# A change to a kernel

A Trainium2 kernel in raw Bass. Each change is traced through the code before it is run; then its result is given, and at the end why.

## The inputs

From the reference program:

~~~python
D_MODEL = 1024
BATCH = 1
SEQ = 256
DEPTH = 2
N_MIXERS = 3
D_PLE = 256
NORM_EPS = 1e-6
Q_BLOCK = 128
NEG_INF = -1e30
MLA_HEADS = 16
MLA_Q_RANK = 384
MLA_KV_RANK = 256
MLA_NOPE = 64
MLA_ROPE = 32
MLA_V = 64
ROPE_THETA = 10000.0
DIL_PATTERNS = ((128, 1), (512, 4), (2048, 16))
DIL_GROUPS = len(DIL_PATTERNS)
DIL_HEADS = 16
DIL_HEAD_DIM = 64
REL_BUCKETS = 32
REL_MAX_DIST = 2048
FOX_HEADS = 16
FOX_HEAD_DIM = 64
D_FF = -(-8 * D_MODEL // (3 * 256)) * 256
HEAD_DIM = 64
N_MIX_HEADS = D_MODEL // HEAD_DIM
CONV_WIDTH = D_MODEL // 4
CONV_GROUPS = CONV_WIDTH // HEAD_DIM
RET_HEADS = (N_MIX_HEADS - CONV_GROUPS) // 2
MOBA_HEADS = N_MIX_HEADS - CONV_GROUPS - RET_HEADS
RET_WIDTH = RET_HEADS * HEAD_DIM
MOBA_WIDTH = MOBA_HEADS * HEAD_DIM
IN_COLS = 4 * RET_WIDTH + 3 * MOBA_WIDTH + 3 * CONV_WIDTH
CONV_K = 3
RET_CHUNK = 128
MOBA_BLOCK = 256
MOBA_TOPK = 3
MOBA_Q_CHUNK = 16
REL_MAX_DIST_2 = 128
ROPE_BASE = 10000.0
DN_ALPHA = (2.0 * DEPTH) ** 0.25
def setup_inputs(seed=0):
    out = dict(first_inputs(seed))
    for name, value in second_inputs(seed + 1).items():
        if name != "x":
            out[name + "_2"] = value
    return out
def setup_inputs(seed=0):
    import zlib
    import numpy as np
    out = dict(_drawn_inputs(seed))
    spreads = {}
    factors = {'rel_bias_2': 4.709}
    for name, (base, spread) in spreads.items():
        noise = np.random.default_rng([zlib.crc32(name.encode()), seed]).standard_normal(out[name].shape)
        drawn = base * np.exp(spread * noise) if base else spread * noise
        out[name] = jnp.asarray(drawn.astype(out[name].dtype))
    for name, factor in factors.items():
        out[name] = (out[name] * factor).astype(out[name].dtype)
    return out
~~~

## The kernel

This version passes the check below. Parts that the changes do not touch are left out, as marked.

~~~python
from contextlib import ExitStack, contextmanager
import math
import numpy as np
import concourse.bass as bass
from concourse import mybir
F32 = mybir.dt.float32
F32R = mybir.dt.float32r
I32 = mybir.dt.int32
BF16 = mybir.dt.bfloat16
ALU = mybir.AluOpType
ACT = mybir.ActivationFunctionType
AX = mybir.AxisListType
P = 128
SEQ = 256
# ... lines 15 to 19 left out
BANK = 512
W = 2048
SLOTS = 3
# ... lines 23 to 25 left out
MLA_GROUP = 4
MLA_STEPS = 16 // MLA_GROUP
DIL = ((128, 1), (512, 4), (2048, 16))
NG = len(DIL)
PAIRS = 8
HD = 64
RH = 6
RW = RH * HD
BUCKETS = 32
CAUSAL_W = P + 2 * P
SPAN = 3 * P
# ... lines 37 to 39 left out
MLA_WIDTHS = (3 * MLA_GROUP * MLA_HD, 2 * MLA_GROUP * NOPE, 2 * MLA_GROUP * MLA_V)
# ... lines 41 to 45 left out
STAGES = (
    ("w_mla_a", 1, (W, W, W)),
    ("w_mla_heads", MLA_STEPS, MLA_WIDTHS),
    ("w_tail0", TAIL1 // 3, (W, W, W)),
    ("w_dil", PAIRS, DIL_WIDTHS),
# ... lines 51 to 59 left out
C_TAIL0 = C_MLA + MLA_STEPS * 3
C_DIL = C_TAIL0 + TAIL1
C_TAIL1 = C_DIL + PAIRS * 6
# ... lines 63 to 81 left out
FFN_AT = (3, 5, 4, 4)
# ... lines 83 to 100 left out
def build(nc, x, pT, positions, inv_freq, gain_fm, shift_fm, gain_rows, onehot, rel_table, rel_table_2, causal, decay,
# ... lines 102 to 106 left out
    with ctx:
        def sb(name, shape, dt=F32, at=ctx):
            return at.enter_context(nc.sbuf_tensor(name, shape, dt))
        def sem(name):
            return ctx.enter_context(nc.semaphore(name))
# ... lines 112 to 123 left out
        ident = sb("ident", [P, P])
# ... lines 125 to 129 left out
        rcos = sb("rcos", [P, TB, HD // 2])
        rsin = sb("rsin", [P, TB, HD // 2])
        pos_i = sb("pos_i", [P, TB], I32)
        pos_f = sb("pos_f", [P, TB])
        inv_f = sb("inv_f", [P, ROPE // 2])
        cos_p = sb("cos_p", [P, TB, ROPE // 2])
        sin_p = sb("sin_p", [P, TB, ROPE // 2])
        stat = sb("stat", [P, 2 * TB])
        bn6 = sb("bn6", [P, TB, 2, 6])
        mv = sb("mv", [P, TB, 2])
        var = sb("var", [P, 2 * RH])
        rstd = sb("rstd", [P, 2 * RH])
        newton = sb("newton", [P, 2 * RH])
        nhalf = sb("nhalf", [P, 8])
        mean12 = sb("mean12", [P, 2 * RH])
# ... lines 145 to 150 stand in the diff
            ht_hi = sb("ht_hi", [P, FT, SEQ], F32R, part)
            ht_lo = sb("ht_lo", [P, FT, SEQ], F32R, part)
            rb_ffn = sb("rb_ffn", [P, SEQ], F32, part)
        with ExitStack() as part:
            oneh = sb("oneh", [BUCKETS + 1, NG + 1, SPAN], F32, part)
            table = sb("table", [BUCKETS + 1, heads_all], F32, part)
            brow = sb("brow", [16, NG + 1, SPAN], F32, part)
            p_raw = sb("p_raw", [P, 2, 2, SEQ], F32, part)
            ang = sb("ang", [P, 3, TB, ROPE // 2], F32, part)
            a_rows = sb("a_rows", [P, TB, MLA_A], F32, part)
            k_rot = sb("k_rot", [P, TB, ROPE], F32, part)
            rtmp = sb("rtmp", [P, 4, TB, MLA_GROUP, ROPE // 2], F32, part)
            q_rows = sb("q_rows", [P, TB, MLA_GROUP, MLA_HD], F32, part)
            k_rows = sb("k_rows", [P, TB, MLA_GROUP, MLA_HD], F32, part)
            v_next = sb("v_next", [P, TB, MLA_GROUP, MLA_V], F32, part)
            v_rows = sb("v_rows", [P, TB, MLA_GROUP, MLA_V], F32, part)
            qT = sb("qT", [MLA_HD, MLA_GROUP, SEQ], F32, part)
# ... lines 168 to 173 stand in the diff
            dbias = sb("dbias", [P, 2, 2, 3 * NG * P], F32, part)
# ... lines 175 to 180 stand in the diff
            sc2 = sb("sc2", [P, RH, CAUSAL_W], F32, part)
            dec = sb("dec", [P, RH, CAUSAL_W], F32, part)
            mqk = sb("mqk", [P, RH // 2, 2, SEQ], F32, part)
            mvr = sb("mvr", [P, TB, RH, HD], F32, part)
            cv = sb("cv", [P, 3, 2, SEQ], F32, part)
            mbias = sb("mbias", [P, RH, CAUSAL_W], F32, part)
        probT2 = mbias[:, :, :].rearrange("p h k -> p (h k)").rearrange("p (j q) -> p j q", q=P)
        def by_head(a, k):
            return a.rearrange("p (h k) -> p h k", k=k)
        psum = ctx.enter_context(nc.psum_tensor("psum", [P, 8, BANK], F32))
        flat = psum[:, :, :].rearrange("p b n -> p (b n)")
        logits = psum[:, 2:2 + RH, 0:CAUSAL_W]
        near, far = slice(0, P), slice(P, CAUSAL_W)
        probs_turned = flat[:, 8 * BANK - RH * CAUSAL_W:]
        def y_rows(y, tb):
            return flat[:, y_at(*y)[tb] * BANK:y_at(*y)[tb] * BANK + D]
# ... lines 197 to 234 left out
        p_hi_ready = sem("p_hi_ready")
        p_ready = sem("p_ready")
        a_copied = sem("a_copied")
        ang_ready = sem("ang_ready")
        sincos = sem("sincos")
        q_copied = sem("q_copied")
        heads_copied = sem("heads_copied")
        roped = sem("roped")
        qk_turned = sem("qk_turned")
        q_ready = sem("q_ready")
        k_ready = sem("k_ready")
# ... lines 246 to 252 stand in the diff
        o_hi = sem("o_hi")
        ot_ready = sem("ot_ready")
        dqk_copied = sem("dqk_copied")
        d_copied = sem("d_copied")
# ... lines 257 to 263 stand in the diff
        d_hi = sem("d_hi")
        d_ready = sem("d_ready")
        ret_copied = sem("ret_copied")
        mqk_copied = sem("mqk_copied")
        mv_copied = sem("mv_copied")
        cv_copied = sem("cv_copied")
        ret_roped = sem("ret_roped")
        ret_turned = sem("ret_turned")
        rqk_ready = sem("rqk_ready")
        ret_scored = sem("ret_scored")
        ret_decayed = sem("ret_decayed")
# ... lines 275 to 285 left out
        dve_step = sem("dve_step")
# ... lines 287 to 291 left out
        def _(sp):
            def load_x(tb):
                sp.dma_start(h[:, tb, :], x[tb * P:(tb + 1) * P, :]).then_inc(x_in[tb], 16)
            def stream(name, at, u, i, per, first):
                c = at + u
                width = STAGE_WIDTHS[name][u]
                off = sum(STAGE_WIDTHS[name][:u])
                if c >= SLOTS:
                    sp.wait_ge(lo_split, c - SLOTS + 1 + per * i)
                src = weights[name][first, :, off:off + width]
                sp.dma_start(raw[:, c % SLOTS, 0:width], src).then_inc(landed[c % SLOTS], 16)
            stream("w_mla_a", 0, 0, 0, 3, 0)
            load_x(0)
            sp.dma_start(ident[:, :], identity).then_inc(ident_in, 16)
# ... lines 306 to 310 left out
            for dst, src in ((inv_f[:, :], inv_freq), (pos_i[:, :], positions), (mask[:, :], causal),
                             (fconv[:, :, :, :], ffn_conv), (mconv[:, :, :, :], mix_conv),
                             (rcos[:, :, :], ret_cos), (rsin[:, :, :], ret_sin)):
                sp.dma_start(dst, src).then_inc(const_in, 16)
# ... lines 315 to 338 left out
        def _(pool):
# ... lines 340 to 346 left out
            for name, n, widths in STAGES:
                per = len(widths)
                if n > 1:
                    with pool.Fori(0, n) as i:
                        for u, width in enumerate(widths):
                            lo_part(at, u, per, i, width)
                else:
                    for u, width in enumerate(widths):
# ... lines 355 to 363 left out
        def _(pe):
            def mm(dst, lhsT, rhs, start, stop):
                return nc.tensor.matmul(dst, lhsT, rhs, start=start, stop=stop)
            def split_x(dst, x_hi, x_lo, hi, lo, start, stop):
                mm(dst, x_hi, hi, start, False)
                mm(dst, x_hi, lo, False, False)
                return mm(dst, x_lo, hi, False, stop)
            def split_w(dst, hi, lo, x_hi, x_lo, start, stop):
                mm(dst, hi, x_hi, start, False)
                mm(dst, hi, x_lo, False, False)
                return mm(dst, lo, x_hi, False, stop)
# ... lines 375 to 383 left out
            def rows_product(c, cols, kts, lhs, banks, first, last, more=0, t=None):
                hi, lo = chunk(c, cols, more)
                for tb in range(TB):
                    tok = slice(tb * P, (tb + 1) * P)
                    for j, kt in enumerate(kts):
                        arrive(t, tb, kt)
                        ins = split_x(banks[tb], lhs[0][:, kt, tok], lhs[1][:, kt, tok], hi[:, j, :], lo[:, j, :],
                                      first and j == 0, last and j == len(kts) - 1)
                ins.then_inc(chunk_used, 1)
            def begin(t, src, ready, c, cols, part):
                turn_block(t, src, ready, 0)
                first = chunk(c, cols)
                part(0, *first, 0)
                turn_block(t, src, ready, 1)
                second = chunk(c + 1, cols)
                part(1, *second, 0)
                part(0, *first, 1).then_inc(chunk_used, 1)
                part(1, *second, 1).then_inc(chunk_used, 1)
            def tiles_product(c, bank, more=0, t=None):
                hi, lo = chunk(c, 2 * P, more)
                for half in range(2):
                    f = slice(half * P, (half + 1) * P)
                    for kt in range(KT):
# ... lines 407 to 409 left out
                        ins = split_w(psum[:, bank, half * SEQ:(half + 1) * SEQ], hi[:, kt, f], lo[:, kt, f],
# ... lines 411 to 419 left out
            def wide_block(tb, m, hi, lo, n, lhs, at, down):
                tok = slice(tb * P, (tb + 1) * P)
                dst = [psum[:, at[tb] + nb, :] for nb in range(2)]
                col = [slice(nb * BANK, (nb + 1) * BANK) for nb in range(2)]
                for j in range(2):
# ... lines 425 to 427 left out
                    for nb in range(2):
                        mm(dst[nb], a_hi, hi[:, j, col[nb]], start, False)
                    for nb in range(2):
                        mm(dst[nb], a_hi, lo[:, j, col[nb]], False, False)
                    for nb in range(2):
                        ins = mm(dst[nb], a_lo, hi[:, j, col[nb]], False, stop)
                return ins
            def wide_end(c, n, lhs, at, down=False, ready=lambda k: None):
                parts = []
                for m in (n - 2, n - 1):
                    hi, lo = chunk(c + m, D)
                    ready(m - (n - 2))
                    parts.append((m, hi, lo))
                    ins = wide_block(0, m, hi, lo, n, lhs, at, down)
                ins.then_inc(y0_ready, 1)
                for m, hi, lo in parts:
                    wide_block(1, m, hi, lo, n, lhs, at, down).then_inc(chunk_used, 1)
            def turn_block(t, src, ready, tb):
                ready(tb)
                for b, bank, kts in turn_parts(t, tb):
                    for n, kt in enumerate(kts):
                        ins = nc.tensor.transpose(psum[:, bank, n * P:(n + 1) * P], src[:, tb, kt * P:(kt + 1) * P], ident[:, :])
                    ins.then_inc(turned, 1)
            def turn(t, src, ready):
                for tb in range(TB):
                    turn_block(t, src, ready, tb)
            def block_ready(t):
                return lambda tb: pe.wait_ge(rows_ready, rows_of(t) + tb + 1)
            def turn_r(count, t):
                pe.wait_ge(r_ready, count)
                for tb in range(TB):
                    ins = mm(psum[:, R_AT[t], tb * P:(tb + 1) * P], rstd[:, tb:tb + 1].to_broadcast([P, P]), ident[:, :], True, True)
# ... lines 460 to 503 left out
            for half in range(2):
                rows_product(half, BANK, range(4 * half, 4 * half + 4), xt,
                             [psum[:, 0, :], psum[:, 2, :]], half == 0, half == 1, 0, T_MLA)
            rows_product(2, MLA_A - BANK, range(KT), xt,
                         [psum[:, 1, 0:MLA_A - BANK], psum[:, 3, 0:MLA_A - BANK]], True, True)
            turn(T_MLA_C, a_rows, lambda tb: pe.wait_ge(a_copied, TB))
            gq, gk = MLA_GROUP * MLA_HD, MLA_GROUP * NOPE
# ... lines 511 to 513 left out
                if t is not None:
                    arrive(t, 1, 4)
                kv = (xt_hi[:, 3:5, :], xt_lo[:, 3:5, :])
                rows_product(c + 1, gk, range(2), kv, [psum[:, 5, 0:gk], psum[:, 5, gk:2 * gk]], True, True, more)
                rows_product(c + 2, gk, range(2), kv, [psum[:, 6, 0:gk], psum[:, 6, gk:2 * gk]], True, True, more)
            def mla_turn(step):
                pe.wait_ge(roped, step + 1)
                pe.wait_ge(heads_copied, step + 1)
                for n, qk in enumerate((q_rows, k_rows)):
                    for hh in range(MLA_GROUP):
                        for tb in range(TB):
# ... lines 525 to 544 stand in the diff
                    rows = slice(64 * (hh % 2), 64 * (hh % 2) + 64)
                    off = (hh // 2) * SEQ
                    far = MLA_GROUP + 2 * hh
                    mm(psum[rows, 7, off:off + P], v_rows[:, 0, hh, :], probT0[:, hh, :], True, True)
                    mm(psum[rows, 7, off + P:off + SEQ], v_rows[:, 0, hh, :], probT0[:, far, :], True, False)
                    ins = mm(psum[rows, 7, off + P:off + SEQ], v_rows[:, 1, hh, :], probT0[:, far + 1, :], False, True)
                ins.then_inc(o_summed, 1)
            mla_gemm(0, 0, T_MLA_C)
            pe.wait_ge(bias_src_in, 48)
            for g in range(NG + 1):
                n = 16 if g < NG else RH
                ins = mm(psum[0:n, BIAS_AT[g], 0:SPAN], table[:, 16 * g:16 * g + n], oneh[:, g, :], True, True)
# ... lines 557 to 563 stand in the diff
            mla_sum(0, lambda: None)
            with pe.Fori(0, MLA_STEPS - 2) as i:
                mla_scores(i + 1)
                mla_gemm(2, 3 * i)
                mla_probs(i + 1)
                mla_turn(i + 2)
                mla_sum(i + 1, lambda: pe.wait_ge(ot_ready, i + 1))
            last = MLA_STEPS - 1
            mla_scores(last)
            for m in range(2):
                pe.wait_ge(ot_ready, m + 1)
# ... lines 575 to 583 left out
            def d_tiles(u, pair0, more, first=False, t=None):
                if u == 2:
                    pe.wait_ge(dqk_copied, NG * (pair0 + more) + 1)
                elif not first:
                    pe.wait_ge(dqk_copied, NG * (pair0 + more))
                tiles_product(C_DIL + 6 * pair0 + u, u % 2, 6 * more, t)
            def d_values(n, pair0, more, first=False):
                if n == 0 and not first:
                    pe.wait_ge(d_copied, pair0 + more)
                kts = (range(0, 3), range(3, 6), range(6, 8))[n]
                rows_product(C_DIL + 6 * pair0 + 3 + n, 3 * P, kts, xt, [psum[:, 3, 0:3 * P], psum[:, 4, 0:3 * P]],
                             n == 0, n == 2, 6 * more)
            def d_scores(pair, par, hh):
                if hh == 0:
                    pe.wait_ge(dqk_copied, NG * (pair + 1))
                else:
                    pe.wait_ge(d_pt, 2 * pair + 1)
                rows = slice(64 * hh, 64 * hh + 64)
                for g in range(NG):
                    q, k = dqk[rows, par, g, 0, :], dqk[rows, par, g, 1, :]
                    mm(psum[:, 5, g * P:(g + 1) * P], q[:, 0:P], k[:, 0:P], True, True)
# ... lines 605 to 611 stand in the diff
                ins.then_inc(d_turned, 1)
            def d_values_sum(pair, par, first=False):
                pe.wait_ge(d_pt, 2 * pair + 2)
# ... lines 615 to 620 stand in the diff
                        mm(psum[rows, 2, 0:P], dv[:, par, 0, g, hh, :], probT1[:, hh, g, :], g == 0, g == NG - 1)
                for g in range(NG):
                    for kb in range(2):
                        for hh in range(2):
                            rows = slice(64 * hh, 64 * hh + 64)
                            ins = mm(psum[rows, 2, P:SEQ], dv[:, par, kb, g, hh, :], probT1[:, hh, NG + 2 * g + kb, :],
                                     g == 0 and kb == 0, g == NG - 1 and kb == 1)
                ins.then_inc(d_summed, 1)
            def d_step(i0, par, more, first=False):
                pair = i0 + more
                d_scores(pair, par, 0)
# ... lines 632 to 638 left out
                d_values_sum(pair, par, first)
# ... lines 640 to 649 left out
            with pe.Fori(0, PAIRS // 2 - 1) as i:
                for u in range(2):
                    d_step(1 + u, 1 - u, 2 * i)
            last = PAIRS - 1
            d_scores(last, 1, 0)
            pe.wait_ge(d_ready, 2)
            pe.wait_ge(d_copied, PAIRS)
# ... lines 657 to 666 left out
            for l in (2, 3):
# ... lines 668 to 670 left out
                def mix_part(half, hi, lo, tb):
                    arrive(t, tb, 4 * half)
                    tok = slice(tb * P, (tb + 1) * P)
# ... lines 674 to 678 left out
                begin(t, (h, t1)[n], block_ready(t), c, BANK, mix_part)
                for b in range(1, 3):
                    if b == 2:
                        pe.wait_ge(ret_copied, 3 * n + 1)
                    for half in range(2):
                        rows_product(c + 2 * b + half, BANK, range(4 * half, 4 * half + 4), xt,
# ... lines 685 to 688 left out
                for b, kts in enumerate((range(0, 3), range(3, 6), range(6, 8))):
# ... lines 690 to 693 left out
                for f in range(RH):
                    for tb in range(TB):
                        off = f * SEQ + tb * P
                        ins = nc.tensor.transpose(flat[:, off:off + P], ret[:, tb, f * P:(f + 1) * P], ident[:, :])
                ins.then_inc(ret_turned, 1)
                pe.wait_ge(mqk_copied, n + 1)
                for hh in (1, 2, 3, 4, 5, 0):
                    if hh == 0:
                        pe.wait_ge(rqk_ready, n + 1)
                    rows = slice(64 * (hh % 2), 64 * (hh % 2) + 64)
                    q, k = mqk[rows, hh // 2, 0, :], mqk[rows, hh // 2, 1, :]
                    mm(logits[:, hh, near], q[:, 0:P], k[:, 0:P], True, True)
                    ins = mm(logits[:, hh, far], q[:, P:SEQ], k, True, True)
# ... lines 707 to 709 left out
                for hh in range(RH):
                    rows = slice(64 * (hh % 2), 64 * (hh % 2) + 64)
                    q, k = rqk[rows, hh // 2, :], rqk[rows, 3 + hh // 2, :]
                    mm(logits[:, hh, near], k[:, P:SEQ], q[:, P:SEQ], True, True)
                    ins = mm(logits[:, hh, far], k[:, 0:P], q, True, True)
# ... lines 715 to 718 left out
                for hh in range(RH):
                    o = slice(hh * HD, (hh + 1) * HD)
                    v = [ret[:, tb, 2 * RW + hh * HD:2 * RW + (hh + 1) * HD] for tb in range(TB)]
                    mm(psum[:, 0, o], dec[:, hh, far][:, 0:P], v[0], True, True)
                    mm(psum[:, 2, o], dec[:, hh, far][:, P:SEQ], v[0], True, False)
                    ins = mm(psum[:, 2, o], dec[:, hh, near], v[1], False, True)
                ins.then_inc(ret_summed, 1)
                pe.wait_ge(m_probs, n + 1)
                for j in range(3 * RH):
                    ins = nc.tensor.transpose(probs_turned[:, j * P:(j + 1) * P], sc2[:, j // 3, (j % 3) * P:(j % 3 + 1) * P], ident[:, :])
# ... lines 729 to 732 left out
                for hh in range(RH):
                    rows = slice(64 * (hh % 2), 64 * (hh % 2) + 64)
                    off = 4 * BANK + (hh // 2) * SEQ
                    mm(flat[rows, off:off + P], mvr[:, 0, hh, :], probT2[:, 3 * hh, :], True, True)
                    mm(flat[rows, off + P:off + SEQ], mvr[:, 0, hh, :], probT2[:, 3 * hh + 1, :], True, False)
                    ins = mm(flat[rows, off + P:off + SEQ], mvr[:, 1, hh, :], probT2[:, 3 * hh + 2, :], False, True)
# ... lines 739 to 750 left out
        def _(act):
# ... lines 752 to 761 left out
            def turn_hi_block(t, dst, tb):
                tok = slice(tb * P, (tb + 1) * P)
                for b, at, kts in turn_parts(t, tb):
# ... lines 765 to 768 left out
                    for n, kt in enumerate(kts):
                        src = psum[:, at, n * P:(n + 1) * P]
                        if t in SHIFTED:
                            ins = nc.scalar.activation(staged[:, n * P:(n + 1) * P], src, ACT.Identity,
                                                       scale=table_of(gains, GAINED + SHIFTED, t, kt),
                                                       bias=table_of(shifts, SHIFTED, t, kt))
                        elif t in GAINED:
                            ins = nc.scalar.activation(dst[:, kt, tok], src, ACT.Copy,
# ... lines 777 to 784 left out
            def squares(tb, src, col):
                nc.scalar.activation(unused[tb], src, ACT.Square, accum_out=stat[:, col:col + 1]).then_inc(squared, 1)
# ... lines 787 to 800 left out
            def load_gain(row, slot):
                act.dma_start(gbuf[:, slot, :], gain_rows[row:row + 1, :].to_broadcast([P, D])).then_inc(g_in[slot], 16)
# ... lines 803 to 828 left out
            def ple(l, t):
# ... lines 830 to 833 left out
                for tb in range(TB):
                    nc.scalar.activation(t1[:, tb, :], flat[:, 2 * tb * BANK:(2 * tb + 2) * BANK],
# ... lines 836 to 856 left out
            for tb in range(TB):
                nc.scalar.activation(a_rows[:, tb, :], flat[:, 2 * tb * BANK:2 * tb * BANK + MLA_A], ACT.Copy,
                                     scale=rstd[:, tb:tb + 1]).then_inc(a_copied, 1)
            act.wait_ge(a_copied, TB)
            for tb in range(TB):
                nc.scalar.activation(unused[tb][:, 0:MLA_Q], a_rows[:, tb, 0:MLA_Q], ACT.Square, accum_out=stat[:, tb:tb + 1])
                nc.scalar.activation(unused[tb][:, MLA_Q:MLA_Q + MLA_KV], a_rows[:, tb, MLA_Q:MLA_Q + MLA_KV],
                                     ACT.Square, accum_out=stat[:, TB + tb:TB + tb + 1]).then_inc(squared, 1)
            turn_hi(T_MLA_C, xt_hi)
            gq, gk = MLA_GROUP * MLA_HD, MLA_GROUP * NOPE
# ... lines 867 to 890 left out
                ahead(c + 1, more, turns)
            def mla_qT(step):
                act.wait_ge(qk_turned, step + 1)
                nc.scalar.activation(qT[:, :, :].rearrange("p h t -> p (h t)"), flat[0:MLA_HD, 3 * BANK:5 * BANK],
                                     ACT.Copy).then_inc(q_ready, 1)
            def mla_exp(step):
                for qb in range(2):
                    act.wait_ge(maxed, 2 * step + qb + 1)
                    for hh in range(MLA_GROUP):
                        part = (slice(hh * P, (hh + 1) * P) if qb == 0
# ... lines 901 to 914 stand in the diff
                act.wait_ge(bias_made, 1)
                for g in range(NG + 1):
                    n = 16 if g < NG else RH
                    ins = nc.scalar.activation(brow[0:n, g, :], psum[0:n, BIAS_AT[g], 0:SPAN], ACT.Copy)
                ins.then_inc(brow_out, 1)
            mla_heads(0, 0, 0, lambda: act.wait_ge(ra_ready, 1), bias_copy)
            mla_qT(0)
            ahead(C_MLA + 2)
            act.wait_ge(brow_out, 1)
            for g in range(NG + 1):
# ... lines 925 to 931 left out
            with act.Fori(0, MLA_STEPS - 2) as i:
# ... lines 933 to 937 left out
            last = MLA_STEPS - 1
# ... lines 939 to 955 left out
            def load_dbias(pair, slot):
                of_head = bias_tiles[0:NG * 16, :, :].rearrange("(g r) q k -> r q g k", g=NG)
                for hh in range(2):
                    src = of_head[pair * 2 + hh]
                    act.dma_start(dbias[:, slot, hh, 0:3 * P].rearrange("p (g k) -> p g k", g=NG),
                                  src[:, :, P:]).then_inc(dbias_in[slot], 16)
                    act.dma_start(dbias[:, slot, hh, 3 * P:].rearrange("p (g k) -> p g k", g=NG),
                                  src).then_inc(dbias_in[slot], 16)
            def d_chunk(u, pair0, more, turns):
                ahead(C_DIL + 6 * pair0 + u, 6 * more, turns)
            def d_copy(par, pair0, more):
                act.wait_ge(chunk_used, C_DIL + 6 * pair0 + 6 + 6 * more)
                for tb in range(TB):
                    ins = nc.scalar.activation(dv[:, par, tb].rearrange("p g h d -> p (g h d)"), psum[:, 3 + tb, 0:3 * P],
                                               ACT.Copy, scale=rstd[:, tb:tb + 1])
                ins.then_inc(d_copied, 1)
            def d_exp(pair, hh):
# ... lines 973 to 985 stand in the diff
                pair, nxt = i0 + more, i0 + 1
                load_dbias(pair + 1, 1 - par)
                d_chunk(0, nxt, more, turns)
                d_exp(pair, 0)
                d_chunk(1, nxt, more, turns)
                d_pcopy(pair, 0)
                d_chunk(2, nxt, more, turns)
                d_exp(pair, 1)
                d_chunk(3, nxt, more, turns)
                d_pcopy(pair, 1)
# ... lines 996 to 1006 left out
            with act.Fori(0, PAIRS // 2 - 1) as i:
                for u in range(2):
                    d_step(1 + u, 1 - u, 2 * i, 4 * i)
            last = PAIRS - 1
# ... lines 1011 to 1024 left out
            for l in (2, 3):
# ... lines 1026 to 1033 left out
                for b in range(3):
# ... lines 1035 to 1037 left out
                    src = psum[:, 2 * (b % 2):2 * (b % 2) + 2, :]
                    if b < 2:
                        ins = nc.scalar.activation(ret[:, :, b * BANK:(b + 1) * BANK], src, ACT.Copy)
                    else:
                        nc.scalar.activation(ret[:, :, 2 * BANK:3 * RW], src[:, :, 0:3 * RW - 2 * BANK], ACT.Copy)
                        ins = nc.scalar.activation(ret[:, :, 3 * RW:], src[:, :, 3 * RW - 2 * BANK:], ACT.Silu)
# ... lines 1044 to 1059 left out
                for m in range(2 * RH):
                    part = sc2[:, m % RH, near if m < RH else far]
                    ins = nc.scalar.activation(part, part, ACT.Exp, bias=nmax[:, m:m + 1], accum_out=rsum[:, m:m + 1])
                ins.then_inc(m_exped, 1)
                def cv_copy(b, bank):
                    act.wait_ge(chunk_used, c + 13 + b)
                    nc.scalar.activation(cv[:, b].rearrange("p f t -> p (f t)"), psum[:, bank, :],
# ... lines 1067 to 1078 left out
                nc.scalar.activation(ot_hi[:, 3:6, :].rearrange("p j t -> p (j t)"), flat[:, 4 * BANK:4 * BANK + 3 * SEQ],
# ... lines 1080 to 1086 left out
        def _(dve):
            v = nc.vector
            steps = [0, None, 0]
            def step(ins):
                steps[0] += 1
                ins.then_inc(dve_step, 1)
                dve.wait_ge(dve_step, steps[0] if steps[1] is None else steps[0] + steps[1] * steps[2])
            @contextmanager
            def loop(n, per):
                begin = steps[0]
                with dve.Fori(0, n) as i:
                    steps[1:] = [i, per]
                    yield i
                assert steps[0] - begin == per, (steps[0] - begin, per)
                steps[0] = begin + per * n
                steps[1:] = [None, 0]
# ... lines 1103 to 1110 left out
            def rsqrt_of(src, eps):
                col = lambda tile, k: tile[:, k:k + 1]
                rounds = []
                for k in src:
                    rounds.append((col(var, k), col(nhalf, k), col(newton, k), col(rstd, k), src[k]))
                for ops in range(9):
                    for n, (a, ha, w, y, s) in enumerate(rounds):
# ... lines 1118 to 1156 left out
            def turn_lo_block(t, hi, lo, tb):
                tok = slice(tb * P, (tb + 1) * P)
                for b, at, kts in turn_parts(t, tb):
# ... lines 1160 to 1166 left out
                    elif t in GAINED:
                        for n, kt in enumerate(kts):
# ... lines 1169 to 1177 left out
            def ffn(l):
                def tile(u, i):
                    bank = psum[:, FFN_AT[l] + u % SLOTS, :]
                    j = u if i is None else u + SLOTS * i
                    dve.wait_ge(chunk_used, C_IN[l] + j + 1)
                    if l < 2:
                        v.tensor_tensor(conv[:, u % SLOTS, :], bank[:, 0:SEQ], rb_ffn[:, :], ALU.mult).then_inc(conv_ready, 1)
                    else:
# ... lines 1186 to 1188 left out
                        step(v.tensor_scalar(s, bank[:, 0:SEQ], cw[2], None, ALU.mult))
                        step(v.scalar_tensor_tensor(s[:, 1:], bank[:, 0:SEQ - 1], cw[1], s[:, 1:], ALU.mult, ALU.add))
                        v.scalar_tensor_tensor(s[:, 2:], bank[:, 0:SEQ - 2], cw[0], s[:, 2:], ALU.mult,
# ... lines 1192 to 1196 left out
                    if l < 2:
                        step(v.tensor_tensor(hid, bank[:, SEQ:2 * SEQ], rb_ffn[:, :], ALU.mult))
                        step(v.tensor_tensor(hid, hid, gate[:, u % SLOTS, :], ALU.mult))
                    else:
                        step(v.tensor_tensor(hid, gate[:, u % SLOTS, :], bank[:, SEQ:2 * SEQ], ALU.mult))
# ... lines 1202 to 1204 left out
                with loop(full, SLOTS * (3 if l < 2 else 4)) as i:
# ... lines 1206 to 1209 left out
            def ple(l):
                for tb in range(TB):
# ... lines 1212 to 1216 left out
                    step(v.tensor_tensor(t1[:, tb, :], t1[:, tb, :], flat[:, (4 + 2 * tb) * BANK:(6 + 2 * tb) * BANK], ALU.mult))
                    v.tensor_tensor(h[:, tb, :], h[:, tb, :], t1[:, tb, :], ALU.add).then_inc(rows_ready, 1)
            def layer_norm(y, t=None):
                last = t is None
                for tb in range(TB):
# ... lines 1222 to 1226 left out
                    v.bn_stats(bn6[:, tb, 0, :], t1[:, tb, 0:BANK])
                    step(v.bn_stats(bn6[:, tb, 1, :], t1[:, tb, BANK:]))
# ... lines 1229 to 1296 left out
            v.tensor_copy(k_rows[:, :, :, NOPE:], k_rot[:, :, :].unsqueeze(2).to_broadcast([P, TB, MLA_GROUP, ROPE]))
            near4, far4 = slice(0, MLA_GROUP * P), slice(MLA_GROUP * P, MLA_GROUP * CAUSAL_W)
            def mla_rope(at):
                heads = [P, TB, MLA_GROUP, half]
                dve.wait_ge(q_copied, at + 1)
                rotate(q_rows[:, :, :, NOPE:NOPE + half], q_rows[:, :, :, NOPE + half:],
                       cos_p[:, :, :].unsqueeze(2).to_broadcast(heads), sin_p[:, :, :].unsqueeze(2).to_broadcast(heads),
                       [rtmp[:, k] for k in range(4)]).then_inc(roped, 1)
            def mla_kT(at):
                dve.wait_ge(qk_turned, at + 1)
                v.tensor_copy(kT[:, :, :].rearrange("p h t -> p (h t)"), flat[0:MLA_HD, 5 * BANK:7 * BANK]).then_inc(k_ready, 1)
            def mla_values(at):
                dve.wait_ge(heads_copied, at + 1)
                v.tensor_copy(v_rows[:, :, :, :], v_next[:, :, :, :]).then_inc(v_ready, 1)
            def mla_softmax(at):
                dve.wait_ge(scored, at + 1)
                parts = ((near4, psum[:, 0, :], mask[:, 0:P], P), (far4, flat[:, BANK:3 * BANK], mask[:, P:], SEQ))
                of = lambda tile, qb: tile[:, qb * MLA_GROUP:(qb + 1) * MLA_GROUP]
                for qb, (part, src, msk, k) in enumerate(parts):
# ... lines 1316 to 1328 stand in the diff
                                ALU.subtract).then_inc(ot_ready, 1)
            def mla_step(at):
                mla_softmax(at)
                mla_rope(at + 1)
                mla_kT(at + 1)
                mla_out(at)
                mla_values(at + 1)
            mla_rope(0)
# ... lines 1337 to 1343 stand in the diff
            add_rms_y(("wo", 0), 0, 1, T_FFN0)
            rms_r()
            r_rows(rb_ffn, 1, T_FFN0)
            ffn(0)
            add_rms_y(("out", 0), 1, 1, T_PLE0)
            ple(0)
            turn_lo(T_DIL, xt_hi, xt_lo)
            rms_r()
            r_rows(rb_dil, 2, T_DIL)
            def d_qk(u, par, pair):
                dve.wait_ge(chunk_used, C_DIL + 6 * pair + u + 1)
                v.tensor_tensor(dqk[:, par, u], psum[:, u % 2, :].rearrange("p (a t) -> p a t", a=2),
                                rb_dil[:, :].unsqueeze(1).to_broadcast([P, 2, SEQ]), ALU.mult).then_inc(dqk_copied, 1)
            def d_step(pair, par, loads, ahead=True):
                dve.wait_ge(dbias_in[par], 16 * 4 * loads)
                for hh in range(2):
                    bias = dbias[:, par, hh, :]
                    dve.wait_ge(d_scored, 2 * pair + hh + 1)
                    parts = ((slice(0, 3 * P), psum[:, 5, 0:3 * P]),
                             (slice(3 * P, 9 * P), flat[:, 6 * BANK:6 * BANK + 6 * P]))
# ... lines 1364 to 1377 stand in the diff
                                ot_hi[:, sl, :].rearrange("p j t -> p (j t)").bitcast(F32), ALU.subtract).then_inc(d_ready, 1)
# ... lines 1379 to 1385 stand in the diff
            add_rms_y(("wo", 1), 0, 2, T_FFN1)
            rms_r()
            r_rows(rb_ffn, 3, T_FFN1)
            ffn(1)
            add_rms_y(("out", 1), 1, 2, T_PLE1)
            ple(1)
            for l in (2, 3):
                n = l - 2
                c = C_MIX[l]
                if n == 0:
                    turn_lo(T_MIX2, xt_hi, xt_lo)
# ... lines 1397 to 1399 left out
                for part in range(2):
                    qk = ret[:, :, part * RW:(part + 1) * RW].rearrange("p b (h d) -> p b h d", d=HD)
                    shape = [P, TB, RH, HD // 2]
                    size = TB * RH * HD // 2
                    tmp = [t1[:, :, :].rearrange("p b f -> p (b f)")[:, k * size:(k + 1) * size]
                           .rearrange("p (b h d) -> p b h d", b=TB, h=RH) for k in range(4)]
                    ins = rotate(qk[:, :, :, 0:HD // 2], qk[:, :, :, HD // 2:],
                                 rcos[:, :, :].unsqueeze(2).to_broadcast(shape), rsin[:, :, :].unsqueeze(2).to_broadcast(shape), tmp)
# ... lines 1408 to 1412 left out
                step(v.scalar_tensor_tensor(sc2[:, :, :], logits, HD ** -0.5, mbias[:, :, :], ALU.mult, ALU.add))
# ... lines 1414 to 1419 left out
                step(v.reciprocal(rinv[:, :], rsum[:, :]))
                for part, k, inv in ((near, P, rinv[:, 0:RH]), (far, SEQ, rinv[:, RH:])):
                    ins = v.tensor_tensor(sc2[:, :, part], sc2[:, :, part],
                                          inv.unsqueeze(2).to_broadcast([P, RH, k]), ALU.mult)
# ... lines 1424 to 1436 left out
                rows = t1[:, :, 0:RW]
                sq = t1[:, :, RW:2 * RW]
                per_head = lambda a: a.rearrange("p b (h d) -> p b h d", d=HD)
                spread = lambda s: s.rearrange("p (b h) -> p b h", b=TB).unsqueeze(3).to_broadcast([P, TB, RH, HD])
                pairs = lambda s: s.rearrange("p (b h) -> p b h", b=TB)
                one = lambda a: a.rearrange("p (h d) -> p h d", d=HD)
# ... lines 1443 to 1446 left out
                step(v.tensor_scalar(mean12[:, :], mean12[:, :], 1.0 / HD, None, ALU.mult))
                for tb in range(TB):
                    mean = mean12[:, tb * RH:(tb + 1) * RH].unsqueeze(2).to_broadcast([P, RH, HD])
                    ins = v.tensor_tensor(one(rows[:, tb]), o_rows[tb], mean, ALU.subtract)
                step(ins)
                step(v.tensor_tensor(sq, rows, rows, ALU.mult))
                step(v.tensor_reduce(pairs(var[:, :]), per_head(sq), AX.X, ALU.add))
                step(v.tensor_scalar(var[:, :], var[:, :], 1.0 / HD, LN_EPS, ALU.mult, ALU.add))
                rsqrt(2 * RH)
                step(v.tensor_tensor(per_head(rows), per_head(rows), spread(rstd[:, :]), ALU.mult))
                for tb in range(TB):
                    v.tensor_tensor(rows[:, tb], rows[:, tb], ret[:, tb, 3 * RW:], ALU.mult).then_inc(rows_ready, 1)
# ... lines 1459 to 1463 left out
                v.tensor_tensor(ot_lo[:, 3:6, :].rearrange("p j t -> p (j t)"), flat[:, 4 * BANK:4 * BANK + 3 * SEQ],
# ... lines 1465 to 1474 left out
STAGE_WIDTHS = {name: ws for name, _, ws in STAGES}
# ... lines 1476 to 1480 left out
def bucket_rows():
    d = (2 * P - 1 - np.arange(SPAN)).astype(np.int64)
    rows = np.zeros((BUCKETS + 1, NG + 1, SPAN), np.float32)
    for g in range(NG + 1):
# ... lines 1485 to 1495 left out
        rows[bucket[valid], g, np.nonzero(valid)[0]] = 1.0
        rows[BUCKETS, g, ~valid] = NEG
    return rows
def constants():
# ... lines 1500 to 1505 left out
    decay = (np.concatenate([far[:, :, 0:P], far], axis=2) * HD ** -0.5).astype(np.float32)
    inv = (np.float32(10000.0) ** (-np.arange(0, HD, 2, dtype=np.float32) / np.float32(HD))).astype(np.float32)
    ang = (np.arange(SEQ, dtype=np.float32)[:, None] * inv[None, :]).astype(np.float32)
    rows = lambda t: np.ascontiguousarray(t.astype(np.float32).reshape(TB, P, HD // 2).transpose(1, 0, 2))
    inv_mla = (np.float32(10000.0) ** (-np.arange(ROPE // 2, dtype=np.float32) / np.float32(ROPE // 2))).astype(np.float32)
    return {
        "causal": causal, "decay": decay, "ret_cos": rows(np.cos(ang)), "ret_sin": rows(np.sin(ang)),
# ... lines 1513 to 1522 left out
def wide(w):
    return [tile(w, range(k, k + 2), slice(0, D)) for k in range(0, w.shape[0] // P, 2)]
def paired(w, n, left, right, step=P):
# ... lines 1526 to 1529 left out
def pack(a):
    out = {}
    wa = a["mla_w_a"][0]
    out["w_mla_a"] = [[tile(wa, range(0, 4), slice(0, BANK)), tile(wa, range(4, 8), slice(0, BANK)),
                       pad(tile(wa, range(0, KT), slice(BANK, MLA_A)))]]
# ... lines 1535 to 1537 left out
    nq, nk = MLA_GROUP * MLA_HD, MLA_GROUP * NOPE
    out["w_mla_heads"] = [[tile(uq, range(0, 3), slice(i * nq, (i + 1) * nq)),
                           tile(uk, range(0, 2), slice(i * nk, (i + 1) * nk)),
                           tile(uv, range(0, 2), slice(i * nk, (i + 1) * nk))] for i in range(MLA_STEPS)]
# ... lines 1542 to 1547 left out
    for i in range(PAIRS):
        at = lambda g, kind: (3 * g + kind) * D + i * P
# ... lines 1550 to 1552 left out
    for l in (2, 3):
        w = a["w_in_2"][l - 2]
        mq, cb = 4 * RW, 7 * RW
        chunks = [tile(w, range(4 * hf, 4 * hf + 4), slice(b * BANK, (b + 1) * BANK)) for b in range(3) for hf in range(2)]
        chunks += paired(w, 3, mq, mq + RW) + by_three(w, slice(mq + 2 * RW, mq + 3 * RW))
        chunks += [tile(w, range(0, KT), slice(cb + b * 2 * P, cb + (b + 1) * 2 * P)) for b in (1, 2, 0)]
# ... lines 1559 to 1597 left out
~~~

## The check

Each version is built for the chip and then run in the instruction-level simulator with its race detector on. The run must end, and the outputs must be finite and agree with the reference within bounds. A version can fail by a data race, a semaphore race, a deadlock, NaN or inf, wrong values, a read of memory that it has not written, or a refusal by the build. The simulator fills memory that was never written with NaN and refuses most reads of bytes that still belong to an earlier tile.

## Change 1, to the kernel above

~~~diff
--- before.py
+++ after.py
@@ -145,6 +145,8 @@
         nmax = sb("nmax", [P, 2 * RH])
         rsum = sb("rsum", [P, 2 * RH])
         rinv = sb("rinv", [P, 2 * RH])
+        rsum_q = sb("rsum_q", [P, 2, MLA_GROUP])
+        rinv_q = sb("rinv_q", [P, 2, MLA_GROUP])
         gate = sb("gate", [P, SLOTS, SEQ])
         conv = sb("conv", [P, SLOTS, SEQ])
         with ExitStack() as part:
@@ -168,6 +170,7 @@
             kT = sb("kT", [MLA_HD, MLA_GROUP, SEQ], F32, part)
             prob0 = sb("prob0", [P, MLA_GROUP * CAUSAL_W], F32, part)
             probT0 = sb("probT0", [P, MLA_GROUP * 3, P], F32, part)
+            over0 = sb("over0", [P, BANK], F32, part)
         with ExitStack() as part:
             dqk = sb("dqk", [P, 2, NG, 2, SEQ], F32, part)
             dv = sb("dv", [P, 2, TB, NG, 2, HD], F32, part)
@@ -175,6 +178,7 @@
             prob1 = sb("prob1", [P, 3 * NG * P], F32, part)
             probT1 = sb("probT1", [P, 2, 3 * NG, P], F32, part)
             rb_dil = sb("rb_dil", [P, SEQ], F32, part)
+            over1 = sb("over1", [P, SEQ], F32, part)
         with ExitStack() as part:
             ret = sb("ret", [P, TB, 4 * RW], F32, part)
             rqk = sb("rqk", [P, RH, SEQ], F32, part)
@@ -246,7 +250,10 @@
         scored = sem("scored")
         maxed = sem("maxed")
         exped = sem("exped")
-        probs_ready = sem("probs_ready")
+        sums_inverted = sem("sums_inverted")
+        sums_spread = sem("sums_spread")
+        over_ready = sem("over_ready")
+        o_scaled = sem("o_scaled")
         p_turned = sem("p_turned")
         pt_ready = sem("pt_ready")
         o_summed = sem("o_summed")
@@ -257,7 +264,8 @@
         d_scored = sem("d_scored")
         d_maxed = sem("d_maxed")
         d_exped = sem("d_exped")
-        d_probs = sem("d_probs")
+        d_inverted = sem("d_inverted")
+        d_scaled = sem("d_scaled")
         d_turned = sem("d_turned")
         d_pt = sem("d_pt")
         d_summed = sem("d_summed")
@@ -525,20 +533,33 @@
                             bank, off = 3 + 2 * n + hh // 2, (hh % 2) * SEQ + tb * P
                             ins = nc.tensor.transpose(psum[0:MLA_HD, bank, off:off + P], qk[:, tb, hh, :], ident[:, :])
                 ins.then_inc(qk_turned, 1)
-            def mla_scores(step):
+            def mla_scores(step, first=False):
+                if not first:
+                    pe.wait_ge(over_ready, step)
                 pe.wait_ge(q_ready, step + 1)
                 pe.wait_ge(k_ready, step + 1)
                 for hh in range(MLA_GROUP):
                     mm(psum[:, 0, hh * P:(hh + 1) * P], qT[:, hh, 0:P], kT[:, hh, 0:P], True, True)
                     ins = mm(flat[:, BANK + hh * SEQ:BANK + (hh + 1) * SEQ], qT[:, hh, P:SEQ], kT[:, hh, :], True, True)
                 ins.then_inc(scored, 1)
+            def spread(bank, off, qb, head0):
+                for hh in range(2):
+                    rows = slice(64 * hh, 64 * hh + 64)
+                    inverse = rinv_q[:, qb, head0 + hh:head0 + hh + 1]
+                    ins = mm(psum[rows, bank, off:off + P], inverse.to_broadcast([P, HD]), ident[:, :], True, True)
+                return ins
             def mla_probs(step):
-                pe.wait_ge(probs_ready, step + 1)
+                pe.wait_ge(exped, 2 * step + 2)
                 for j in range(3 * MLA_GROUP):
                     ins = nc.tensor.transpose(flat[:, j * P:(j + 1) * P], prob0[:, j * P:(j + 1) * P], ident[:, :])
                 ins.then_inc(p_turned, 1)
             def mla_sum(step, bank_free):
                 pe.wait_ge(pt_ready, step + 1)
+                pe.wait_ge(sums_inverted, step + 1)
+                for j in range(MLA_GROUP // 2):
+                    for qb in range(2):
+                        ins = spread(0, j * SEQ + qb * P, qb, 2 * j)
+                ins.then_inc(sums_spread, 1)
                 pe.wait_ge(v_ready, step + 1)
                 bank_free()
                 for hh in range(MLA_GROUP):
@@ -557,7 +578,7 @@
             ins.then_inc(bias_made, 1)
             mla_turn(0)
             pe.wait_ge(brow_out, 1)
-            mla_scores(0)
+            mla_scores(0, True)
             mla_gemm(1)
             mla_probs(0)
             mla_turn(1)
@@ -605,7 +626,7 @@
                     ins = mm(flat[:, 6 * BANK + g * SEQ:6 * BANK + (g + 1) * SEQ], q[:, P:SEQ], k[:, :], True, True)
                 ins.then_inc(d_scored, 1)
             def d_turn(pair, hh):
-                pe.wait_ge(d_probs, 2 * pair + hh + 1)
+                pe.wait_ge(d_exped, 4 * pair + 2 * hh + 2)
                 for j in range(3 * NG):
                     ins = nc.tensor.transpose(flat[:, 5 * BANK + j * P:5 * BANK + (j + 1) * P],
                                               prob1[:, j * P:(j + 1) * P], ident[:, :])
@@ -615,6 +636,9 @@
                 pe.wait_ge(d_copied, pair + 1)
                 if not first:
                     pe.wait_ge(d_ready, pair)
+                pe.wait_ge(d_inverted, 2 * pair + 2)
+                for qb in range(2):
+                    spread(2, SEQ + qb * P, qb, 0)
                 for g in range(NG):
                     for hh in range(2):
                         rows = slice(64 * hh, 64 * hh + 64)
@@ -901,14 +925,14 @@
                                 else slice(MLA_GROUP * P + hh * SEQ, MLA_GROUP * P + (hh + 1) * SEQ))
                         m = qb * MLA_GROUP + hh
                         ins = nc.scalar.activation(prob0[:, part], prob0[:, part], ACT.Exp, bias=nmax[:, m:m + 1],
-                                                   accum_out=rsum[:, m:m + 1])
+                                                   accum_out=rsum_q[:, qb, hh:hh + 1])
                     ins.then_inc(exped, 1)
             def mla_pT(step):
                 act.wait_ge(p_turned, step + 1)
                 nc.scalar.activation(probT0[:, :, :].rearrange("p j q -> p (j q)"), flat[:, 0:3 * BANK],
                                      ACT.Copy).then_inc(pt_ready, 1)
             def mla_out(step):
-                act.wait_ge(o_summed, step + 1)
+                act.wait_ge(o_scaled, step + 1)
                 nc.scalar.activation(ot_hi[:, bass.ds(2 * step, 2), :].rearrange("p j t -> p (j t)"), psum[:, 7, :],
                                      ACT.Copy).then_inc(o_hi, 1)
             def bias_copy():
@@ -973,13 +997,13 @@
                 for qb, part in enumerate((slice(0, 3 * P), slice(3 * P, 9 * P))):
                     act.wait_ge(d_maxed, 4 * pair + 2 * hh + qb + 1)
                     nc.scalar.activation(prob1[:, part], prob1[:, part], ACT.Exp, bias=nmax[:, qb:qb + 1],
-                                         accum_out=rsum[:, qb:qb + 1]).then_inc(d_exped, 1)
+                                         accum_out=rsum_q[:, qb, hh:hh + 1]).then_inc(d_exped, 1)
             def d_pcopy(pair, hh):
                 act.wait_ge(d_turned, 2 * pair + hh + 1)
                 nc.scalar.activation(probT1[:, hh].rearrange("p j q -> p (j q)"),
                                      flat[:, 5 * BANK:5 * BANK + 9 * P], ACT.Copy).then_inc(d_pt, 1)
             def d_out(pair):
-                act.wait_ge(d_summed, pair + 1)
+                act.wait_ge(d_scaled, pair + 1)
                 nc.scalar.activation(ot_hi[:, bass.ds(pair, 1), :].rearrange("p j t -> p (j t)"), psum[:, 2, 0:SEQ],
                                      ACT.Copy).then_inc(d_hi, 1)
             def d_step(i0, par, more, turns):
@@ -1316,13 +1340,14 @@
                     step(v.scalar_tensor_tensor(by_head(prob0[:, part], k), by_head(src, k), MLA_HD ** -0.5,
                                                 msk.unsqueeze(1).to_broadcast([P, MLA_GROUP, k]), ALU.mult, ALU.add))
                     v.tensor_reduce(of(nmax, qb), by_head(prob0[:, part], k), AX.X, ALU.max, negate=True).then_inc(maxed, 1)
-                for qb, (part, src, msk, k) in enumerate(parts):
-                    dve.wait_ge(exped, 2 * at + qb + 1)
-                    step(v.reciprocal(of(rinv, qb), of(rsum, qb)))
-                    inv = of(rinv, qb).unsqueeze(2).to_broadcast([P, MLA_GROUP, k])
-                    ins = v.tensor_tensor(by_head(prob0[:, part], k), by_head(prob0[:, part], k), inv, ALU.mult)
-                ins.then_inc(probs_ready, 1)
+                dve.wait_ge(exped, 2 * at + 2)
+                v.reciprocal(rinv_q[:, :, :], rsum_q[:, :, :]).then_inc(sums_inverted, 1)
             def mla_out(at):
+                dve.wait_ge(sums_spread, at + 1)
+                v.tensor_copy(over0[:, :], psum[:, 0, :]).then_inc(over_ready, 1)
+                dve.wait_ge(over_ready, at + 1)
+                dve.wait_ge(o_summed, at + 1)
+                v.tensor_tensor(psum[:, 7, :], psum[:, 7, :], over0[:, :], ALU.mult).then_inc(o_scaled, 1)
                 dve.wait_ge(o_hi, at + 1)
                 v.tensor_tensor(ot_lo[:, bass.ds(2 * at, 2), :].rearrange("p j t -> p (j t)"), psum[:, 7, :],
                                 ot_hi[:, bass.ds(2 * at, 2), :].rearrange("p j t -> p (j t)").bitcast(F32),
@@ -1337,7 +1362,7 @@
             mla_values(0)
             mla_kT(0)
             mla_step(0)
-            with loop(MLA_STEPS - 2, 5) as i:
+            with loop(MLA_STEPS - 2, 3) as i:
                 mla_step(i + 1)
             mla_softmax(MLA_STEPS - 1)
             mla_out(MLA_STEPS - 1)
@@ -1364,14 +1389,14 @@
                     for qb, (part, src) in enumerate(parts):
                         step(v.scalar_tensor_tensor(prob1[:, part], src, HD ** -0.5, bias[:, part], ALU.mult, ALU.add))
                         v.tensor_reduce(nmax[:, qb:qb + 1], prob1[:, part], AX.X, ALU.max, negate=True).then_inc(d_maxed, 1)
-                    for qb, (part, src) in enumerate(parts):
-                        dve.wait_ge(d_exped, 4 * pair + 2 * hh + qb + 1)
-                        step(v.reciprocal(rinv[:, qb:qb + 1], rsum[:, qb:qb + 1]))
-                        ins = v.tensor_scalar(prob1[:, part], prob1[:, part], rinv[:, qb:qb + 1], None, ALU.mult)
-                    ins.then_inc(d_probs, 1)
+                    dve.wait_ge(d_exped, 4 * pair + 2 * hh + 2)
+                    v.reciprocal(rinv_q[:, :, hh:hh + 1], rsum_q[:, :, hh:hh + 1]).then_inc(d_inverted, 1)
                     if ahead:
                         for u in ((0, 1), (2,))[hh]:
                             d_qk(u, 1 - par, pair + 1)
+                dve.wait_ge(d_summed, pair + 1)
+                step(v.tensor_copy(over1[:, :], psum[:, 2, SEQ:2 * SEQ]))
+                v.tensor_tensor(psum[:, 2, 0:SEQ], psum[:, 2, 0:SEQ], over1[:, :], ALU.mult).then_inc(d_scaled, 1)
                 dve.wait_ge(d_hi, pair + 1)
                 sl = bass.ds(pair, 1)
                 v.tensor_tensor(ot_lo[:, sl, :].rearrange("p j t -> p (j t)"), psum[:, 2, 0:SEQ],
@@ -1379,7 +1404,7 @@
             for u in range(NG):
                 d_qk(u, 0, 0)
             d_step(0, 0, 1)
-            with loop(PAIRS // 2 - 1, 2 * 2 * 4) as i:
+            with loop(PAIRS // 2 - 1, 2 * (2 * 2 + 1)) as i:
                 for u in range(2):
                     d_step(1 + u + 2 * i, 1 - u, 1 + u + i)
             d_step(PAIRS - 1, 1, PAIRS // 2, False)
~~~

### Trace

1. Hunks in the diff's order.
 - `rsum_q`, `rinv_q`: two [P, 2, 4] fp32 tiles in the outer context, 32 B each.
 - `over0` [P, 512] joins the MLA part. `over1` [P, 256] joins the dilated part.
 - Semaphores: `probs_ready` becomes `sums_inverted`, `sums_spread`, `over_ready`, `o_scaled`. `d_probs` becomes `d_inverted`, `d_scaled`.
 - PE: `mla_scores` waits `over_ready`. The new `spread` writes a broadcast inverse to bank 0 (MLA) or bank 2 columns 256..511 (dilated). `mla_probs` and `d_turn` wait on the exps.
 - ACT: `accum_out` goes to `rsum_q`. `mla_out` and `d_out` wait `o_scaled` and `d_scaled`.
 - DVE: one reciprocal replaces the normalisation. Bank 7 or bank 2 is scaled in place. Loop counts go 5 to 3 and 16 to 10.

2. Does `spread` compute the right thing? `lhsT` is `inverse.to_broadcast([P, HD])`, K = 128 and M = 64; `rhs` is `ident`. The product at [m, n] is inv[n]. Rows 64*hh hold head `head0 + hh`. For MLA, j = 0,1 and qb = 0,1 give offsets 0, 128, 256, 384, which fill bank 0. The output uses `rows = 64 * (hh % 2)`, `off = (hh // 2) * SEQ`, with qb 1 at `off + P`. Head 3 is at rows 64..127, columns 256..511, and its inverse comes from j = 1, hh = 1, head0 + hh = 3. These match. The operand form is that of `turn_r`, all fp32. Dividing after the value product is algebraically the same, and exps after subtracting the maximum are at most 1. The layout closes.

3. Is bank 0 free when `spread` writes it? At step 0 PE transposes `prob0` into banks 0..2, ACT copies them out and increments `pt_ready`, and `mla_sum(0)` begins with `pe.wait_ge(pt_ready, step + 1)`. The ACT read has finished. PE then waits `sums_inverted` >= 1, so `rinv_q` is written. DVE waits `sums_spread` >= 1 before copying bank 0, while PE can only be in bank 7. Does the next score matmul overwrite it? `mla_scores(1)` waits `over_ready` >= 1, the increment of that very copy. Middle trip i = 1: `mla_scores(2)` waits 2, met by `mla_out(1)`. Last: `mla_scores(3)` waits 3, met by `mla_out(2)` in `mla_step(2)`. Only step 0 skips the wait, and no spread precedes it. The q banks of `mla_gemm` are in omitted lines; k and v use 5 and 6, and `mla_turn` uses 3..6.

4. Bank 7: PE writes and increments `o_summed`; DVE waits it, multiplies in place and increments `o_scaled`; ACT waits that, copies, increments `o_hi`; DVE waits that and subtracts, giving `ot_ready`. In the loop `mla_sum(i + 1)` waits `ot_ready` >= i + 1 before bank 7. No two engines meet there. The multiply has one PSUM input and one SBUF input, with a 4-byte output, so the PSUM rules are met. The copy to `over0` is followed by `dve.wait_ge(over_ready, at + 1)`, which covers the same-engine read-after-write about which the Trainium skill's VectorE page warns.

5. Can the longer chain deadlock? DVE runs softmax(at), rope(at+1), kT(at+1), out(at), values(at+1). ACT's `mla_out(at)` now also needs DVE to pass rope and kT of at+1. PE's `mla_sum(at)` already follows `mla_turn(at + 1)`, which waits `roped` and `heads_copied` at at+2, so `o_summed` already implied rope(at+1) and ACT's head copies; kT needs only `qk_turned`, issued before the sum. `v_ready` for at came from the previous DVE step. `sums_inverted` comes before rope. No cycle.

6. Reuse of small tiles and `prob0`. DVE rewrites `rinv_q` in softmax(at+1), after `sums_spread` at+1 was waited. ACT rewrites `rsum_q` after `maxed` of at+1, which DVE increments after the reciprocal and after the waited multiplies. PE transposes `prob0` after `exped` >= 2*step+2, both halves. DVE rewrites it after `scored` of at+1, issued on PE after the transposes, and the TensorE page states that matmuls complete in program order. Both exps having been waited on, nothing else touches it.

7. `step` counts. `mla_softmax` had 2 + 2 steps, now 2. Old total 5 leaves one for `rotate`; new total 3 agrees. Dilated: per hh 2 steps, plus one copy, is 5 per pair and 10 per trip, which is `2 * (2 * 2 + 1)`. The loop assert holds.

8. Dilated bank 2. `d_values_sum(p)` waits `d_ready` >= p unless first, then `d_inverted` >= 2p+2, then spreads to columns 256..511. Tiles use banks 0, 1; values 3, 4; scores and transposes 5..7. Do the `start` flags break a sum? The PSUM page says a first matmul clears bits of its whole bank and the quadrants written. Both spreads finish before the first sum. The 0:P groups of hh 0 and 1 lie in different quadrants. The P:SEQ groups start after the 0:P groups end. A cleared bit never meets an open group.

9. Dilated DVE tail for pair 0: wait `d_summed` >= 1, copy with `step`, multiply to `d_scaled`, wait `d_hi`. Pair 7 is the same with 8. `rsum_q` column hh is written by two ACT exps, and DVE waits `4 * pair + 2 * hh + 2`: 2, 4, then 6, and 32 for the last. Column 0's reciprocal and column 1's exp touch different bytes. `rinv_q` for p+1 is rewritten after `d_summed` p+1, which follows PE's spread reads. `prob1` for hh = 1 is rewritten after `d_scored`, whose scores waited `d_pt` of hh = 0.

10. Does ACT's `d_out` wait close a cycle? `d_scaled` needs DVE past `d_qk(2, ., pair + 1)`, hence chunk u = 2 of the next pair consumed by PE. ACT issues `d_chunk(0, ...)`, which works two chunks ahead, before `d_exp(pair, 0)`, so its part precedes `d_out`. The rest of ACT's step is left out. DVE already waited on `d_summed` indirectly through `d_hi`, so it gains no wait on anything later.

11. Space. MLA part: 6144+216+6144+4096+384+5376+256+2048+3072+3072+2048+2048+4096+4096+6144+6144 = 55384, plus 2048 = 57432. Dilated: 12288+6144+18432+4608+9216+1024 = 51712, plus 1024 = 52736. Retention part: 12288+6144+9216+9216+6144+3072+6144+9216 = 61440, still the largest. The peak grows by only 64 B.

12. Aliasing, since the parts start at one base. Could a retention tile be filled while `over1` is live? `mbias` covers 52224..61440; `over1` covers 51712..52736, so 512 B now overlap where the old dilated part stopped short. The line that loads `mbias` is left out. If issued after ACT's last `d_out`, it is ordered behind `d_scaled`; an earlier prefetch would be a race. `over0` at about 55384..57432 also lies in `mbias`, whose lower part already overlapped `probT0`, so a load during most of MLA was excluded. This remains a possibility only, not a finding.

13. Weighing. All printed waits, counts, layouts and operands close. The riskiest new access is `spread` into bank 0, closed by `pe.wait_ge(pt_ready, step + 1)` before and `pe.wait_ge(over_ready, step)` after. The residual risk is an unseen prefetch of `mbias`. The forecast is that the version passes.

Verdict before the run: it passes the check (chance of passing: 83 in 100).

### Result

The version passed the check. It also gave the right result on a Trainium2 chip.

## Why change 1 passed

A near version failed with a data race:

~~~text
PsumBankConflict: PSUM bank conflict (core 0): DVE READ(psum) and the earlier PE WRITE(psum) both use PSUM bank 2, partitions 0-31, and nothing orders them: the earlier instruction is PE instruction #2505 and engine DVE is only synchronized with PE instructions through #2494.
Prior Instruction I-2457 :  PE Matmult out=[dt.float32@psum_set+1152:[[4096, 64], [1, 128]]] in=[dt.float32@probT1_set+640:[[2304, 128], [1, 128]], dt.float32@dv_set+128:[[1536, 128], [1, 64]]] start_tensor_calc=False stop_tensor_calc=False tile_size=(128, 64) tile_position=(0, 0) 
[cut]
~~~

From that version to this one:

~~~diff
--- before.py
+++ after.py
@@ -266,5 +266,4 @@
         d_exped = sem("d_exped")
         d_inverted = sem("d_inverted")
-        d_spread = sem("d_spread")
         d_scaled = sem("d_scaled")
         d_turned = sem("d_turned")
@@ -640,6 +639,5 @@
                 pe.wait_ge(d_inverted, 2 * pair + 2)
                 for qb in range(2):
-                    ins = spread(2, SEQ + qb * P, qb, 0)
-                ins.then_inc(d_spread, 1)
+                    spread(2, SEQ + qb * P, qb, 0)
                 for g in range(NG):
                     for hh in range(2):
@@ -1397,7 +1395,6 @@
                         for u in ((0, 1), (2,))[hh]:
                             d_qk(u, 1 - par, pair + 1)
-                dve.wait_ge(d_spread, pair + 1)
+                dve.wait_ge(d_summed, pair + 1)
                 step(v.tensor_copy(over1[:, :], psum[:, 2, SEQ:2 * SEQ]))
-                dve.wait_ge(d_summed, pair + 1)
                 v.tensor_tensor(psum[:, 2, 0:SEQ], psum[:, 2, 0:SEQ], over1[:, :], ALU.mult).then_inc(d_scaled, 1)
                 dve.wait_ge(d_hi, pair + 1)
~~~

The weak point is bank 2 in the dilated part. `spread(2, SEQ + qb * P, qb, 0)` puts the inverses in columns 256..511, while the output sums fill columns 0..255 of the same bank and partitions. The PSUM skill page decides it: two engines collide per bank and quadrant, even on disjoint columns, so PSUM must be guarded by bank.

Here `dve.wait_ge(d_summed, pair + 1)` stands before `v.tensor_copy(over1[:, :], psum[:, 2, SEQ:2 * SEQ])`, so PE has finished all 18 sum matmuls. The next pair's writes wait for `d_ready`, after the last DVE read.

The near version waited only for `d_spread` before the copy, and for `d_summed` after it. The message names a DVE read synchronised through PE #2494 and a PE write #2505 in bank 2. The printed matmul writes psum+1152, bank 2 column 128, from `dv`+128 and `probT1`+640: g = 1, kb = 0, hh = 0, the eleventh sum matmul. Eleven before #2505 is #2494, the last spread. The message does not print the DVE instruction, but the count makes the `over1` copy very likely.

The MLA half can copy early because its spread is in bank 0 and its sums in bank 7.

The trace in hindsight. The forecast was right. Step 9 lists the deciding order, `d_summed`, then the copy, but gives no reason for it. Step 8 tests only the accumulate bits of bank 2, not a DVE read against PE writes there, and step 13 names bank 0 in the MLA part as riskiest. The bank conflict was thus closed by a line quoted but not weighed. Step 3 also leaves out what PE writes to bank 0 after the last `mla_sum`; those lines are not printed. Step 12 rested on the left-out load of `mbias`, and step 10 partly on ACT's unseen lines. The pass settles both doubts for the simulator's check; the chip's right result agrees.

To carry over. When a change parks a helper value in spare columns of a PSUM bank that TensorE is still filling, check that the other engine's read waits for the last matmul into that bank, not just for the helper's own write.
